# A change to a kernel

A Trainium2 kernel in Tile. Each change is traced through the code before it is run; then its result is given, and at the end why.

## The inputs

From the reference program:

~~~python
D_MODEL = 1024
BATCH = 1
SEQ = 256
DEPTH = 4
CTX_LEN = 256
GRID_W = 64
N_MIXERS = 3
CHUNK = 128
N_RET = (DEPTH + 2) // 3
N_MLSTM = (DEPTH + 1) // 3
N_RWKV = DEPTH // 3
RET_HEADS = 4
RET_DK = D_MODEL // RET_HEADS
RET_QK = RET_HEADS * RET_DK
RET_V = 2 * D_MODEL
RET_DV = RET_V // RET_HEADS
RET_IN = 2 * RET_QK + 2 * RET_V
ROPE_BASE = 10000.0
MLSTM_INNER = 2 * D_MODEL
MLSTM_HEADS = 4
MLSTM_DH = MLSTM_INNER // MLSTM_HEADS
QKV_BLOCK = 4
N_QKV_BLOCKS = MLSTM_INNER // QKV_BLOCK
MLSTM_CONV = 3
RWKV_N = 64
RWKV_HEADS = D_MODEL // RWKV_N
RWKV_DECAY_LORA = 64
RWKV_A_LORA = 64
DEEPNORM_ALPHA = (2.0 * DEPTH) ** 0.25
DEEPNORM_BETA = (8.0 * DEPTH) ** -0.25
LN_EPS = 1e-5
HEAD_NORM_EPS = 1e-6
RWKV_GN_EPS = 64e-5
kernel_name = "hybrid_retnet_mlstm_rwkv7_deepnorm_dit"
~~~

The reference program's inputs, by name, type and shape:

~~~text
x: float32 [1, 256, 1024]
c: float32 [1, 1024]
ctx: float32 [1, 256, 1024]
c_ctx: float32 [1024]
ada_w: float32 [4, 1024, 3072]
ada_b: float32 [4, 3072]
ln_g: float32 [4, 1024]
ln_b: float32 [4, 1024]
ret_w_in: float32 [2, 1024, 6144]
ret_decay: float32 [2, 2, 4]
ret_w_out: float32 [2, 2048, 1024]
ml_w_in: float32 [1, 1024, 4096]
ml_conv_w: float32 [1, 3, 2048]
ml_conv_b: float32 [1, 2048]
ml_w_qkv: float32 [1, 3, 512, 4, 4]
ml_gate_w: float32 [1, 2, 6144, 8]
ml_gate_b: float32 [1, 2, 8]
ml_skip: float32 [1, 2048]
ml_gn_g: float32 [1, 2048]
ml_w_out: float32 [1, 2048, 1024]
rk_mix: float32 [1, 6, 1024]
rk_w_rkvg: float32 [1, 4, 1024, 1024]
rk_w0: float32 [1, 2, 1024]
rk_w1: float32 [1, 2, 1024, 64]
rk_w2: float32 [1, 2, 64, 1024]
rk_a0: float32 [1, 2, 1024]
rk_a1: float32 [1, 2, 1024, 64]
rk_a2: float32 [1, 2, 64, 1024]
rk_k_k: float32 [1, 1024]
rk_k_a: float32 [1, 1024]
rk_r_k: float32 [1, 16, 64]
rk_gn_g: float32 [1, 1024]
rk_gn_b: float32 [1, 1024]
rk_w_out: float32 [1, 1024, 1024]
~~~

## The kernel

This version passes the check below. Parts that the changes do not touch are left out, as marked.

~~~python
from contextlib import ExitStack
import numpy as np
import concourse.bass as bass
import concourse.tile as tile
from concourse import mybir
F32 = mybir.dt.float32
F32R = mybir.dt.float32r
PSUM = bass.MemoryType.PSUM
DRAM = bass.MemoryType.DRAM
ACT = mybir.ActivationFunctionType
OP = mybir.AluOpType
D = 1024
KT = D // 128
T = 512
HALF = 256
ALPHA = (2.0 * 4) ** 0.25
LN_EPS = 1e-5
HEAD_EPS = 1e-6
GN_EPS = 64e-5
CTX, LAT = 0, 1
QSLOTS = dict(q=6, lnsq=2, lnt=2)
FILL = (1, 1, 0, 1, 1, 1, 0)
MSEQ = "Z0 Z2 F0 S0 X Z4 Z3 Z1 Z5 Z7 V0 R0 Z6 A F1 A W0 S1 V1 O0 F2 R1 W1 O1 A S2 V2 A R2 A F3 W2 S3 V3 R3 A W3 O2"
STN, FPM = 12, 2
LNV = (0, 1, 4)
S1, S2, GSTEP = 1, 2, 4
CS, AKN, GN, WN, RBN, KBN = 8, 8, 4, 4, 5, 2
ENG = (0, 0, 1, 1, 1, 0, 0, 0)
EARLY, FIN = 0, 3
TPW = 2, 4, 4
UPS = ()
ORDER = "P0 P1 G0 G1 G2 G3 H0 H1 H2 H3 I0 J0 A0 T0-1 T1-1 T2-1 T3-1"
CS2 = {"th": 2}
RET_SLOTS = dict(v=(8, "vh vl qh sg"), z=(5, "zl"), colb=(1, "colb"), m=(3, "mself mtmp"), p=(1, "p32"), s=(29, ""), lnpart=(1, "lnpart"))
ADA3 = 0, 0, 0, 0, 0, 0, 1, 6
REST = 12, 3, 0, 0
ML_SLOTS = dict(x=(8, "xc"), sd=(7, "sd sq gq gc"), s=(5, ""), w=(5, "xmr W rd dm"), wqk=(2, "wqkh lss ngm"), v=(9, "vh vl xcs szt xm gwt"), wv=(1, "wv"))
M1_SLOTS = dict(z=(12, "zh zl ng"), m=(4, "szr wqkl"), xm=(3, "acc cv Wl colb lnpart rxm"))
def f(ap):
    return ap.bitcast(F32)
class Norm:
# ... lines 42 to 71 left out
    def stats(self):
        net, nc, i, st = self.net, self.net.nc, self.i, self.st
        col = net.pq.tile([128, 6], F32, tag="lncol", bufs=2, name="lncol")
        dm, v, rs = col[:, 0:2], col[:, 4:6], col[:, 2:4]
        part, pc = net.t("lnpart"), net.pt("ps", 4)
        nc.scalar.activation(part, self.sums, ACT.Copy, scale=1.0 / 32)
# ... lines 78 to 83 left out
        ps = net.rows(col[:, 0:4], T)
# ... lines 85 to 106 left out
    def late(self):
        nc = self.net.nc
        for k in range(KT):
            x = self.x[k]
            nc.gpsimd.tensor_tensor(out=x, in0=x, in1=self.rs, op=OP.mult)
            nc.gpsimd.tensor_scalar(out=x, in0=x, scalar1=self.cs[:, 2, k:k + 1], scalar2=self.cs[:, 3, k:k + 1], op0=OP.mult, op1=OP.add)
class Net:
    def __init__(self, es, tc, a, out, nlayers=4):
# ... lines 115 to 125 left out
        c = lambda name, *shape: self.const.tile([128, *shape], F32, name=name)
# ... lines 127 to 142 left out
        self.X = [self.px.tile([128, T], F32, tag=f"x{k}", name=f"x{k}") for k in range(KT)]
# ... lines 144 to 146 left out
    def rsqrt(self, out, x):
        self.nc.gpsimd.tensor_tensor(out=out, in0=x, in1=self.nhalf[:, 0:x.shape[-1]], op=OP.pow)
    def pool(self, es, name, bufs, **kw):
        return es.enter_context(self.tc.tile_pool(name=name, bufs=bufs, **kw))
    def filler(self, n=0):
        if self.fill and FILL[n]:
            self.ada(*self.fill.pop(0))
    def run_late(self):
        for ln in self.late:
            ln.late()
        self.late = []
    def open_pw(self, name, bufs=(3, 4, 4), side="right"):
        self.pw_bufs = bufs
        self.pw_es = ExitStack()
        self.pw = self.pool(self.pw_es, "pw" + name, 3, side=side)
    def open_po(self, name):
        self.po_es = ExitStack()
        self.po = self.pool(self.po_es, "po" + name, 4, space=PSUM)
    def open_slots(self, es, name, groups, side="left"):
        pool = self.pool(es, name, 1, side=side)
        self.groups.update({n: (pool, tag, bufs) for tag, (bufs, names) in groups.items() for n in names.split() + [""] * (tag == "s")})
    def t(self, name, dt=F32, n=512):
        pool, tag, bufs = self.groups.get(name) or self.groups[""]
        t = pool.tile([128, 512], dt, tag=tag, bufs=bufs, name=name)
        return t if n == 512 else t[:, 0:n]
    def q(self, name, n=HALF):
        tag = name if name in QSLOTS else "q"
        t = self.pq.tile([128, HALF], F32, tag=tag, bufs=QSLOTS[tag], name=name)
        return t if n == HALF else t[:, 0:n]
    def new_h(self, i=0):
        if i == 2:
            self.h32 = self.ph.tile([128, KT, 512], F32, tag="A", name="h32")
            return
        self.hA = self.ph.tile([128, KT, 512], F32R, tag="A", name="hA")
        self.hB = self.ph.tile([128, KT, 512], F32R, tag="B", name="hB")
        self.hH = [self.hA[:, k] for k in range(KT)]
        self.hL = [self.hB[:, k] for k in range(KT)]
    def pt(self, tag, n=512):
        pool = self.po if tag == "po" else self.psum
        t = pool.tile([128, 512], F32, tag=tag, name=tag)
        return t if n == 512 else t[:, 0:n]
    def raw(self, src, n):
        t = self.pw.tile([128, 1024], F32, tag="wraw", bufs=self.pw_bufs[0], name="wraw")
        self.nc.sync.dma_start(t.rearrange("p (k n) -> p k n", n=n), src)
        return t
    def split(self, t, n):
        nc = self.nc
        h = self.pw.tile([128, 1024], F32R, tag="wh", bufs=self.pw_bufs[1], name="wh")
        l = self.pw.tile([128, 1024], F32R, tag="wl", bufs=self.pw_bufs[2], name="wl")
        nc.scalar.activation(h, t, ACT.Copy)
        self.nsplit += 1
        (nc.gpsimd if self.nsplit % 4 in self.psplit else nc.vector).tensor_tensor(out=l, in0=t, in1=f(h), op=OP.subtract)
        r = lambda x: x.rearrange("p (k n) -> p k n", n=n)
        return r(h), r(l)
    def unit(self, w, n0, n=256, lo=0, hi=None):
        src = w[:, n0:n0 + n].rearrange("(k p) n -> p k n", p=128)
        out = []
        g = 1024 // n
        for k0 in range(lo, hi or src.shape[1], g):
            h, l = self.split(self.raw(src[:, k0:k0 + g], n), n)
            out += [(h[:, k], l[:, k]) for k in range(g)]
        return out
    def mm3(self, ps, lhs, rhs, start=True, stop=True):
        mm = self.nc.tensor.matmul
        mm(ps, lhs[0], rhs[0], start=start, stop=False)
        mm(ps, lhs[0], rhs[1], start=False, stop=False)
        mm(ps, lhs[1], rhs[0], start=False, stop=stop)
    def proj(self, w, c, lo, hi):
        ps = self.pt("pp", hi - lo)
        s = slice(c * 128, c * 128 + 128)
        for k in range(KT):
            self.mm3(ps, (w[k][0][:, s], w[k][1][:, s]), (self.hH[k][:, lo:hi], self.hL[k][:, lo:hi]), k == 0, k == KT - 1)
        return ps
    def first_proj(self, jobs, by_k=False, po=4):
        out = [self.pt("po" if n < po else "pp", T - lo) for n, (_, _, lo) in enumerate(jobs)]
        if by_k:
# ... lines 223 to 235 left out
    def halves(self, src, h, l, eng=None):
        self.nc.scalar.activation(h, src, ACT.Copy)
        (eng or self.nc.vector).tensor_tensor(out=l, in0=src, in1=f(h), op=OP.subtract)
        return h, l
    def ada(self, i, pieces, nb=4, slots=None):
        nc = self.nc
        if i not in self.mods:
            self.mods[i] = self.const.tile([128, 24, 2], F32, name=f"mod{i}")
        mod = self.mods[i]
        w = self.a["ada_w"]
        raw, cols, bank, small = slots or (self.raw, 1024, lambda: self.pt("ps"), lambda: self.q("adatr"))
# ... lines 247 to 261 left out
    def shift(self, i, k, st):
        return self.mods[i][:, k, st:st + 1]
    def scale1(self, i, k, st):
        return self.mods[i][:, 8 + k, st:st + 1]
    def gate(self, i, k, st):
        return self.mods[i][:, 16 + k, st:st + 1]
    def make_h(self, i, k, st, src, s, b):
        nc = self.nc
        sl = slice(st * HALF, st * HALF + HALF)
        out = self.h32[:, k, sl] if i == 2 else self.q("hfull")
        nc.vector.tensor_scalar(out=out, in0=src, scalar1=s, scalar2=b, op0=OP.mult, op1=OP.add)
        if i != 2:
            h, l = self.hH[k][:, sl], self.hL[k][:, sl]
            nc.scalar.activation(h, out, ACT.Copy)
            (nc.gpsimd if k % 2 else nc.vector).tensor_tensor(out=l, in0=out, in1=f(h), op=OP.subtract)
    def start(self):
        nc = self.nc
        units = self.first = [[], []]
        with ExitStack() as es:
            ps = self.pool(es, "st", 1, side="right")
            def raw(src, n):
                t = ps.tile([128, 1024], F32, tag="raw", bufs=STN, name="raw")
                nc.sync.dma_start(t.rearrange("p (k n) -> p k n", n=n), src)
                return t
# ... lines 286 to 298 left out
    def add_out(self, i, c, st, ps):
        sl = slice(st * HALF, st * HALF + HALF)
        x = self.X[c][:, sl]
        self.nc.vector.scalar_tensor_tensor(out=x, in0=ps, scalar=self.gate(i, c, st), in1=x, op0=OP.mult, op1=OP.add)
# ... lines 303 to 355 left out
    def columns(self, ps, parts):
        for n, (t, x) in enumerate(parts):
            self.nc.tensor.matmul(ps[:, t:t + 1], x, self.ones[:, 0:1], start=n == 0, stop=n == len(parts) - 1)
    def rows(self, col, n, tag="ps"):
        b = self.t("colb", n=n)
        self.nc.vector.tensor_copy(b.rearrange("p (t m) -> p t m", m=128), col.unsqueeze(2).broadcast_to([128, n // 128, 128]))
        ps = self.pt(tag, n)
        for t in range(n // 128):
            self.nc.tensor.matmul(ps[:, t * 128:t * 128 + 128], b[:, t * 128:t * 128 + 128], self.ident, start=True, stop=True)
        return ps
    def rsqrt_rows(self, squares, n, scale, eps, tag="ps"):
        nc = self.nc
        m = n // 128
        col = self.pq.tile([128, 4], F32, tag="col", bufs=2, name="col")[:, 0:m]
        pc = self.pt(tag, m)
        self.columns(pc, [(t, x[:, t * 128:t * 128 + 128]) for x in squares for t in range(m)])
        nc.scalar.activation(col, pc, ACT.Identity, scale=scale, bias=eps)
        self.rsqrt(col, col)
        return self.rows(col, n, tag)
    def retention(self, i, j):
# ... lines 376 to 378 left out
        with ExitStack() as es:
            cst = self.pool(es, f"rc{i}", 1)
            c = lambda name, *shape: cst.tile([128, *shape], F32, name=name)
# ... lines 382 to 399 left out
            def first(h):
                qk, v = self.ret_qk(h, *args), []
                self.ret_v(h, v, 0, w_in)
                return qk, v
# ... lines 404 to 450 left out
    def ret_v(self, h, v, u, w_in):
        w = self.unit(w_in, 2048 + 512 * h + 256 * u)
        o = slice(u * 256, u * 256 + 256)
        for tt in range(4):
            if u == 0:
                v.append((self.t("vh", F32R), self.t("vl", F32R)))
            ps = self.pt("pp", 256)
            s = slice(tt * 128, tt * 128 + 128)
            for k in range(KT):
                self.mm3(ps, (self.hH[k][:, s], self.hL[k][:, s]), w[k], k == 0, k == KT - 1)
            self.halves(ps, v[tt][0][:, o], v[tt][1][:, o])
    def ret_values(self, h, qk, v, w_in, w_out, streams, rope, w384, lg, lgx):
# ... lines 463 to 466 left out
        P = []
        for jt in range(4):
# ... lines 469 to 476 left out
            for st in ([CTX, LAT] if n == T else [LAT]):
                m = mx if jt < 2 and st == LAT else ms
                o = slice(st * HALF - lo, st * HALF - lo + HALF)
                nc.vector.scalar_tensor_tensor(out=p32[:, o], in0=ps[:, o], scalar=1.0 / 16, in1=m[:, u], op0=OP.mult, op1=OP.mult)
# ... lines 481 to 486 left out
        for c in range(4):
            ps = self.pt("po", nq)
            s = slice(c * 128, c * 128 + 128)
            for jt in range(4):
# ... lines 491 to 514 left out
    def mlstm(self, i, j):
        nc, a = self.nc, self.a
        w_in, w_out = a["ml_w_in"][j], a["ml_w_out"][j]
        with ExitStack() as es:
# ... lines 519 to 523 left out
            c = lambda name, *shape: cst.tile(list(shape), F32, name=name)
# ... lines 525 to 533 left out
            def gate_weights(g):
                ps = self.pt("ps")
                for k in range(4):
                    kt = 4 * g + k
                    wt = [t[:, k * 128:k * 128 + 128] for t in gwt[g]]
                    s, s2 = slice(k * 32, k * 32 + 32), slice(128 + k * 32, 160 + k * 32)
                    nc.tensor.matmul(ps[:, s], wt[0], gq[0][:, kt], start=True, stop=False)
                    nc.tensor.matmul(ps[:, s], wt[1], gq[1][:, kt], start=False, stop=True)
                    nc.tensor.matmul(ps[:, s2], wt[2], gq[2][:, kt], start=True, stop=True)
                for n, t in ((0, gcx), (1, gcv)):
                    nc.scalar.activation(t[:, 4 * g:4 * g + 4], ps[:, n * 128:n * 128 + 128].rearrange("p (k n) -> p k n", n=32), ACT.Copy)
            def gate_load(g):
                gwt[g] = [self.t("gwt") for _ in range(3)]
                for x in range(3):
                    nc.sync.dma_start(gwt[g][x].rearrange("p (k n) -> p k n", n=128), a["ml_wT"][x][:, 4 * g:4 * g + 4])
            xcd = self.dram.tile([8, 128, T], F32, name="xcd")
            xm, xc, gwt = [], [], {}
            xmd = self.dram.tile([16, 128, T], F32, name="xmd")
            gps = self.pt("po")
            first = [self.unit(w_in, u * 256) for u in range(2)]
            first = self.first_proj([(w, cc, 0) for w in first for cc in range(2)], po=FPM)
            for u in range(8):
# ... lines 556 to 580 left out
                if u % 2:
                    gate_weights(u // 2)
                    for tiles, g in ((xm, gcv), (xc, gcx)):
                        for q in range(4):
                            kt = 2 * u - 2 + q
                            nc.tensor.matmul(gps[32 * q:32 * q + 32], g[:, kt], tiles[kt], start=u == 1 and tiles is xm,
                                             stop=u == 7 and tiles is xc, tile_position=(0, 32 * q))
            gates, cols = self.ml_gates(gps, sel, gb, cst), None
            sz = [self.dram.tile([128, T], F32, name=f"sz{k}") for k in range(16)]
            xd = [self.dram.tile([128, T], F32, name=f"xe{k}") for k in range(KT)]
# ... lines 591 to 594 left out
            def Z(u):
                nonlocal cols
                w = self.unit(w_in, 2048 + u * 256)
                for cc in range(2):
                    ps = self.proj(w, cc, 0, T)
                    t = self.t("szt")
                    nc.scalar.activation(t, ps, ACT.Silu)
                    nc.sync.dma_start(sz[2 * u + cc], t)
                for _ in range(GSTEP):
                    cols = next(gates, None) or cols
            def F(h):
                nonlocal cols
                for cols in gates:
                    pass
                if h >= 2:
                    for c in range(4):
                        xc[4 * h + c] = self.t("xc")
                        nc.sync.dma_start(xc[4 * h + c], xcd[4 * h + c - 8])
                st["f", h] = self.ml_front(h, xc, cols[0], masks)
            def S(h):
                st["s", h] = self.ml_scores(h, st["f", h], *cols[1:])
            def V(h):
                st["v", h] = self.ml_v(h, xmd)
            def R(h):
                st["r", h] = self.ml_rd(st["s", h][1])
            def W(h):
                st["z", h] = self.ml_values(h, st["s", h][0], st["r", h], st["v", h], gng, sz, xc, skip)
            def O(h):
                self.out_rows(i, w_out, 512 * h, st["z", h], 0, (CTX, LAT))
            def X(_):
                self.X = [self.px.tile([128, T], F32, tag=f"x{k}", name=f"x{k}") for k in range(KT)]
                for k in range(KT):
                    nc.sync.dma_start(self.X[k], xd[k])
            def A(_):
                self.filler()
# ... lines 630 to 633 left out
    def ml_gates(self, gps, sel, gb, cst):
# ... lines 635 to 640 left out
        for n, t in ((0, ig), (1, fg)):
            ps = self.pt("ps")[0:64]
            nc.tensor.matmul(ps, sel[:, n], gs, start=True, stop=True)
            nc.scalar.activation(t, ps, ACT.Identity, bias=gb[:, n:n + 1])
        yield
        lf = yield from self.log_sigmoid_(fg, r)
        B, G = r("B"), r("G")
        def scan(out, x, op, other):
            nc.vector.tensor_tensor_scan(out=out[0:32], data0=other[0:32], data1=x[0:32], initial=0.0, op0=op[0], op1=op[1])
            yield
            init = 0.0
            for s in (slice(0, HALF), slice(HALF, T)):
                rv = lambda t: t[32:64, s][:, ::-1]
                nc.vector.tensor_tensor_scan(out=rv(out), data0=rv(other), data1=rv(x), initial=init, op0=op[0], op1=op[1])
                init = out[32:64, s.start:s.start + 1]
            yield
# ... lines 657 to 662 left out
        dg = self.dram.tile([64, T], F32, name="dg")
        nc.sync.dma_start(dg, G)
        cols = []
        for t, nm in ((ig, "gcol"), (B, "ecol")):
            col = cst.tile([128, 4, 64], F32, name=nm)
            ps = self.pt("ps")
            for jt in range(4):
                nc.tensor.transpose(ps[:, jt * 64:jt * 64 + 64], t[:, jt * 128:jt * 128 + 128], self.ident[0:64, 0:64])
# ... lines 671 to 673 left out
    def ml_front(self, h, xc, dg, masks):
# ... lines 675 to 677 left out
        for n in range(2):
            t = self.t("wt")
            nc.sync.dma_start(t.rearrange("p (k n) -> p k n", n=128), a["ml_wT"][n][:, k0:k0 + 4])
            wt.append(t)
        ps = self.pt("ps")
        for c in range(4):
            s = slice(c * 128, c * 128 + 128)
            nc.tensor.matmul(ps[:, s], wt[1][:, s], wt[0][:, s], start=True, stop=True)
        wqk = self.halves(ps, self.t("wqkh", F32R), self.t("wqkl", F32R))
        if h:
            hA = self.ph.tile([128, KT, 512], F32R, tag="A", name="mA")
            hB = self.ph.tile([128, KT, 512], F32R, tag="B", name="mB")
            xt, ut = ([(t[:, c], t[:, 4 + c]) for c in range(4)] for t in (hA, hB))
        else:
            xt = [(self.t("zh", F32R), self.t("zl", F32R)) for c in range(4)]
            ut = [[self.px.tile([128, T], F32R, tag=f"x{2 * c + n}", name="mu") for n in range(2)] for c in range(4)]
# ... lines 694 to 700 left out
        for c in range(4):
            ps = self.pt("ps")
            s = slice(c * 128, c * 128 + 128)
            self.mm3(ps, [t[:, s] for t in wqk], x[c])
# ... lines 705 to 714 left out
    def ml_scores(self, h, parts, gcol, ecol):
        nc = self.nc
        x, u, ng, ngm = parts
        SD = {}
        for jt in range(4):
# ... lines 720 to 727 left out
            n = T - lo
            ps = self.pt("ps", n)
            s = slice(jt * 128, jt * 128 + 128)
            for c in range(4):
# ... lines 732 to 734 left out
            for d in range(2):
# ... lines 736 to 743 left out
                SD[jt, d] = sd
        pc = self.pt("ps", 8)
        add = lambda o, x, y: nc.gpsimd.tensor_tensor(out=o, in0=x, in1=y, op=OP.add)
        parts = []
# ... lines 748 to 757 left out
        den = self.pq.tile([128, 8], F32, tag="den", bufs=2, name="den")
# ... lines 759 to 764 left out
    def ml_rd(self, den):
        out = []
        for d in range(2):
            r = self.t("rd")
            self.nc.scalar.activation(r, self.rows(den[:, 4 * d:4 * d + 4], T), ACT.Copy)
            out.append(r)
        return out
    def ml_v(self, h, xmd):
# ... lines 773 to 776 left out
        for jt in range(4):
            ps = self.pt("ps")
            xm = self.t("xmr").rearrange("p (k n) -> p k n", n=128)
            nc.sync.dma_start(xm, xmd[k0:k0 + 4, :, jt * 128:jt * 128 + 128].rearrange("k p n -> p k n"))
            for c in range(4):
                s = slice(c * 128, c * 128 + 128)
                nc.tensor.matmul(ps[:, s], xm[:, c], wv[:, s], start=True, stop=True)
            vh, vl = self.t("vh", F32R), self.t("vl", F32R)
            nm = self.pq.tile([128, 1], F32, tag="nm", bufs=4, name="nm")
# ... lines 786 to 791 left out
    def ml_values(self, h, SD, rd, v, gng, sz, xc, skip):
# ... lines 793 to 795 left out
        for c in range(4):
            t = self.t("szr")
            nc.sync.dma_start(t, sz[k0 + c])
            szr.append(t)
        po = [self.pt("po") for _ in range(4)]
        for jt in range(4):
            vh, vl = v[jt]
            lo = 0 if jt < 2 else HALF
            n = T - lo
            W = self.t("W", n=n)
# ... lines 806 to 837 left out
    def spans(jt, d):
        if jt < 2:
            return [slice(jt * 128, T)] if d == 0 else [slice(0, T)] if jt else [slice(0, 128), slice(HALF, T)]
        return [slice(jt * 128, T)] if d == 0 else [slice(HALF, jt * 128 + 128)]
    def rwkv(self, i, j):
        nc, a = self.nc, self.a
        mm = nc.tensor.matmul
        with ExitStack() as es:
            prk = self.pool(es, "rk", 1)
            c = lambda name, *shape: prk.tile([128, *shape], F32, name=name)
            K = {}
# ... lines 849 to 854 left out
            def load(names):
                for nm, _ in names:
                    nc.sync.dma_start(K[nm], a["rk_" + nm])
            def load_rest():
                load(consts[4:])
                nc.vector.tensor_scalar(out=K["ka2"], in0=K["ka"], scalar1=-1.0, scalar2=2.0, op0=OP.mult, op1=OP.add)
                for nm in ("w0", "a0", "rk"):
                    nc.vector.tensor_scalar(out=K[nm], in0=K[nm], scalar1=0.5, scalar2=None, op0=OP.mult)
# ... lines 863 to 868 left out
            B = {nm: self.dram.tile([8, 128, T], F32, name="m" + nm) for nm in ("k", "kk", "r", "g", "z")}
            B["V"] = self.dram.tile([T, D], F32, name="mV")
            xd = [self.dram.tile([128, T], F32, name=f"xd{p}") for p in range(8)]
# ... lines 872 to 887 left out
            with ExitStack() as eo:
                self.groups = {}
                self.open_slots(eo, "ro", dict(s=(10, "")), side="right")
                z = [(self.t("zh", F32R), self.t("zl", F32R)) for _ in range(4)]
                for p, pair in enumerate(z):
                    self.halves(zc[p], *[x[:, 0:HALF] for x in pair], nc.gpsimd)
                    for j, t in last.items():
# ... lines 895 to 898 left out
    def rk_pair(self, tag):
        return [self.t(tag, F32R) for _ in range(2)]
    def rk_project(self, K, B, p1, p0, load_rest):
        nc, a = self.nc, self.a
        mm = nc.tensor.matmul
        cs = lambda name: p0.tile([128, 4, 128], F32, tag="cs", bufs=CS, name=name).rearrange("p q t -> p (q t)")
        h = self.h32
        xx = self.ph.tile([128, KT, 512], F32, tag="B", name="xx")
# ... lines 907 to 934 left out
        def mixed(m, k, sl=slice(0, T)):
            t = self.t("rxm")[:, sl]
            nc.vector.scalar_tensor_tensor(out=t, in0=xx[:, k, sl], scalar=K["mix"][:, m, k:k + 1], in1=h[:, k, sl], op0=OP.mult, op1=OP.add)
            return t
        def mix_split(m, sl=slice(0, T)):
            if sl.start == 0:
                hs = [self.rk_pair("szr") for _ in range(2)]
                for pool, tag, n in ((p0, "AD0", 1024), (p1, "W0", 1536), (p1, "W1", 1536)):
                    t = pool.tile([128, n], F32R, tag=tag, bufs=1, name="xk")
                    hs.append((t[:, 0:512], t[:, 512:1024]))
                hs += [self.rk_pair("zh") for _ in range(3)]
                self.hH, self.hL = zip(*hs)
            for k in range(KT):
                self.halves(mixed(m, k, sl), self.hH[k][:, sl], self.hL[k][:, sl])
        def lora(sl):
            for ps, (m, out, fn), w in zip(lps, loras, lw):
                for k in range(KT):
                    mm(ps[:, sl], w[:, k], mixed(m, k, sl), start=k == 0, stop=k == KT - 1)
                nc.scalar.activation(out[:, sl], ps[:, sl], fn)
        w = a["rk_w_rkvg"]
        loras = (1, K["tw"], ACT.Tanh), (4, K["ta"], ACT.Copy)
        lw = [p0.tile([128, KT, 128], F32, tag=tag, bufs=1, name="lw") for tag in ("LS", "O2")]
# ... lines 957 to 963 left out
        first = self.first_proj([(x, cc, 0) for x in wu for cc in range(2)])
        lps = [self.pt("ps") for _ in loras]
        lora(slice(0, T))
        for u in range(0, 4, 2):
            kk, nps = [], self.pt("ps")
            for p in range(2 * u, 2 * u + 4):
                if u and p % 2 == 0:
                    wk = self.unit(w[1], p * 128)
                ps = self.proj(wk, p % 2, 0, T) if u else first[p]
                t, t2 = cs("kt"), p1.tile([128, 768], F32, tag="AK", bufs=4, name="kkt")[:, 0:512]
# ... lines 974 to 979 left out
                j = 32 * (p % 4)
                mm(nps[j:j + 32], K["hs32"], s, start=True, stop=True, tile_position=(0, j))
            rn = cs("rn")
            nc.scalar.activation(rn, nps, ACT.Sqrt)
            nc.vector.tensor_scalar(out=rn, in0=rn, scalar1=1e-12, scalar2=None, op0=OP.max)
            nc.vector.reciprocal(rn, rn)
            for p in range(2 * u, 2 * u + 4):
                ps = self.pt("ps")
                j = 32 * (p % 4)
                mm(ps, K["hb32"][j:j + 32], rn[j:j + 32], start=True, stop=True, tile_position=(j, 0))
                t = kk[p % 4]
                nc.vector.tensor_tensor(out=t, in0=t, in1=ps, op=OP.mult)
                nc.sync.dma_start(B["kk"][p], t)
        return h, xx
    def rk_rest(self, K, B, xd, h, xx, few, pairs):
# ... lines 995 to 997 left out
        def mix(m):
            hs = []
            for k in range(KT):
                t = self.t("rxm")
                nc.vector.scalar_tensor_tensor(out=t, in0=xx[:, k], scalar=K["mix"][:, m, k:k + 1], in1=h[:, k], op0=OP.mult, op1=OP.add)
                hs.append(self.halves(t, *pairs[m](k)))
            return hs
        def keep(fn, ps, dst):
            for c in range(0, ps.shape[-1], 256):
                ev[0] += 1
                t = few[ev[0] % len(few)]
                nc.scalar.activation(t, ps[:, c:c + 256], fn)
                nc.sync.dma_start(dst[:, c:c + 256], t)
        def by_feature(hs, w, fn, dst):
            for u in range(4):
                wu = self.unit(w, u * 256)
                for cc in range(2):
                    ps = self.pt("pp")
                    s = slice(cc * 128, cc * 128 + 128)
                    for k in range(KT):
                        self.mm3(ps, (wu[k][0][:, s], wu[k][1][:, s]), hs[k], k == 0, k == KT - 1)
                    keep(fn, ps, dst[2 * u + cc])
                    yield
# ... lines 1021 to 1028 left out
        for u in range(4):
            wu = self.unit(w[2], u * 256)
            for tt in range(4):
                ps = self.pt("pp", 256)
                s = slice(tt * 128, tt * 128 + 128)
                for k in range(KT):
# ... lines 1035 to 1040 left out
    def rk_core(self, es, e0, K, B, xd, h, xx, p1, p0):
        nc = self.nc
        mm = nc.tensor.matmul
        pg = self.pool(es, "g2", 1, space=PSUM)
        pool = {}
        tl = lambda tag, n, *shape: pool.get(tag, p1).tile([128, *shape], F32, tag=tag, bufs=n, name=tag)
        def slot(name):
            p, tag, n = pool.get(name) or (p0, "cs", CS)
            return p.tile([128, 4, 128], F32, tag=tag, bufs=n, name=name)
        fin = lambda name: pool["fin"].tile([128, 4, 128], F32, tag="fin", bufs=FIN, name=name)
        bank = lambda tag: self.pt(tag).rearrange("p (q t) -> p q t", q=4)
        two = lambda: pg.tile([128, 4, 256], F32, tag="g2", bufs=2, name="g2")
        copy = lambda o, x: nc.scalar.activation(o, x, ACT.Copy)
        vcopy = lambda o, x: nc.vector.tensor_copy(o, x)
        cat = lambda t: t.rearrange("p h t -> p (h t)")
        class Ring:
            def __init__(self, tiles, init=lambda t: None):
                self.t, self.n, self.init = [], 0, init
                self.more(tiles)
            def more(self, tiles):
                self.t += tiles
                for t in tiles:
                    self.init(t)
            def next(self):
                self.n += 1
                return self.t[(self.n - 1) % len(self.t)]
        zero = lambda t: (nc.gpsimd if ENG[4] else nc.vector).memset(t, 0.0)
        own = lambda p, name, ms, *shape: [p.tile([128, *shape], F32, name=f"{name}{m}") for m in ms]
        few = [self.q(nm) for nm, n in QSLOTS.items() for _ in range(n)]
        f32r = lambda p, tag, n, cols: p.tile([128, cols], F32R, tag=tag, bufs=n, name=tag)
        def spare(k):
            if k < 2:
                return [f32r(p1, "AK", 4, 768)[:, 0:512] for _ in range(2)]
            if k < 5:
                t = f32r(p0, ("AD0", "LS", "O2")[k - 2], 1, 1024)
                return t[:, 0:512], t[:, 512:1024]
            if k < 7:
                return [self.px.tile([128, 512], F32R, tag=f"x{2 * k - 6 + n}", name="xv") for n in range(2)]
            return self.rk_pair("zh")
        pairs = {0: lambda k: self.rk_pair("zh" if k < 6 else "szr"), 3: spare, 5: lambda k: self.rk_pair("zh" if k < 5 or k == 7 else "szr")}
        rest = self.rk_rest(K, B, xd, h, xx, few[8:], pairs)
        first = lambda n: [next(rest, None) for _ in range(n)]
        first(REST[0])
        pa = self.ph.tile([128, 4, 2, 4, 2, 64], F32, tag="A", name="bdA")
        pb = self.ph.tile([128, 8, 4, 2, 64], F32, tag="B", name="bdB")
        rb, rk = Ring([pa[:, m] for m in (0, 1)], zero), Ring([pa[:, m] for m in (2, 3)][:KBN], zero)
        rV, rR = [Ring([pb[:, m] for m in ms], zero) for ms in ((0, 1), (2, 3))]
        M = pb[:, 4:8].rearrange("p u q h t -> p (u q) h t")
        zero(M)
        roff = Ring([t[:, k:k + 128].rearrange("p (q t) -> p q t", q=4) for t in few[:4] for k in (0, 128)])
        rLo = Ring([t.rearrange("p (t b) -> p t b", b=8) for t in few[4:8]])
        rW = Ring([p1.tile([128, 4, 2, 192], F32, tag=f"W{m}", bufs=1, name=f"W{m}") for m in range(2)], lambda t: nc.gpsimd.tensor_copy(
            t[:, :, :, 128:192], K["II"].unsqueeze(1).unsqueeze(1).broadcast_to([128, 4, 2, 64])))
        rRB = Ring([self.px.tile([128, 4, 128], F32, tag=f"x{m}", name=f"RB{m}") for m in range(4)])
        rL = Ring(own(p0, "eL", range(2), 4, 2, 65), lambda t: nc.vector.memset(t[:, :, :, 0:1], 1.0))
        block = lambda tag: p0.tile([128, 32, 32], F32, tag=tag, bufs=1, name=tag)
        rA = Ring([block("AD0")], zero)
        rAK = Ring([p1.tile([128, 4, 192], F32, tag="AK", bufs=4, name="AK") for _ in range(4)])
        S = {}
        Y, bon = {}, {}
        hrk = p1.tile([128, 8, 32], F32, name="hrk")
        for p in range(8):
            nc.vector.tensor_scalar(out=hrk[:, p], in0=K["hs32"], scalar1=K["rk"][:, p:p + 1], scalar2=None, op0=OP.mult)
        c0 = -0.5 * float(np.exp(-0.5))
        E_L, E_B, E_K, E_Y, E_V = [nc.gpsimd if x else nc.vector for x in ENG[:3] + ENG[6:8]]
        qcopy = copy if ENG[5] & 1 else vcopy
        gcopy = copy if ENG[5] & 2 else vcopy
        if ENG[3]:
            vcopy = copy
        chunk = lambda d, s: s if d == 0 else (3 - s if s < 4 else 11 - s)
        def prep(d, s0, hf):
            lo = 64 * min(chunk(d, s0), chunk(d, s0 + 1))
            tok, P = slice(lo, lo + 128), slice(4 * hf, 4 * hf + 4)
            tile_ = lo // 128
            st = lambda t: t.rearrange("p q (s t) -> p q s t", s=2)
            rev = (lambda t: t) if d == 0 else (lambda t: t[:, :, ::-1])
            def load(nm):
                t = slot(nm)
                nc.sync.dma_start(t, B[nm][P, :, tok].rearrange("q p t -> p q t"))
                return t
            kk, k, r_ = load("kk"), load("k"), load("r")
            z = two().rearrange("p (x q) (y t) -> p x (q y) t", x=2, y=2)
            for p in range(4):
                gp = 4 * hf + p
                for x, (w, tt) in enumerate((("w2", "tw"), ("a2", "ta"))):
                    r = slice(64 * (d ^ x), 64 * (d ^ x) + 64)
                    mm(z[:, x, p], K[w][r, gp * 128:gp * 128 + 128], K[tt][r, tok], start=True, stop=True, tile_position=(r.start, 0))
            em, th = slot("em"), slot("th")
            L = em
# ... lines 1130 to 1160 left out
            nc.gpsimd.tensor_tensor(out=kd, in0=kd, in1=r_, op=OP.mult)
            return [dict(d=d, s=s0 + x, hf=hf, ch=chunk(d, s0 + x), W=W[:, :, x], bb=bb[:, x], kb=kb[:, x], Dc=Dc[64:128, :, :, x], P=P, kr=(kd, tile_) if x else None)
                    for x in range(2)]
        def grams1(u, b0, AD):
            d, W = u["d"], u["W"]
            g = two()
            for p in range(4):
                mm(g[:, p, 0:192], cat(u["bb"][:, p]), W[:, p], start=True, stop=True)
            off = u["off"] = roff.next()
            for q in range(4):
                r, half = slice(32 * q, 32 * q + 32), q % 2
                (vcopy if half else copy)(AD[r, :, b0:b0 + 4].rearrange("p t q -> p q t"), g[r, :, 32 * half:32 * half + 32])
            for h in range(2):
                r = slice(64 * h, 64 * h + 32)
                copy(off[r], g[r, :, 32:64])
            t = u["RB"] = rRB.next()
            nc.vector.tensor_tensor(out=t[:, :, 0:64], in0=g[:, :, 64:128], in1=K["mrb"][:, d].unsqueeze(1).broadcast_to([128, 4, 64]), op=OP.mult)
            copy(t[:, :, 64:128], g[:, :, 128:192])
        def grams2(u):
            d, W = u["d"], u["W"]
            g = two()
            for p in range(4):
                mm(g[:, p, 0:192], cat(u["kb"][:, p]), W[:, p], start=True, stop=True)
            if u["kr"]:
                kr, tile_ = u["kr"]
                key, o = (tile_, u["hf"]), g[:, 2:4, 192:256]
                for p in range(4):
                    j = slice(32 * p, 32 * p + 32)
                    mm(o[j], hrk[:, 4 * u["hf"] + p], kr[:, p], start=True, stop=True, tile_position=(0, 32 * p))
                if key not in bon:
                    bon[key] = p1.tile([128, 2, 64], F32, tag="bon", bufs=4, name="bon")
                    copy(bon[key], o)
                else:
                    nc.vector.tensor_tensor(out=bon[key], in0=bon[key], in1=o, op=OP.add)
            t = u["AK"] = rAK.next()
            nc.vector.tensor_tensor(out=t[:, :, 0:128], in0=g[:, :, 0:128], in1=K["mak"][:, d].unsqueeze(1).broadcast_to([128, 4, 128]), op=OP.mult)
            copy(t[:, :, 128:192], g[:, :, 128:192])
        def solve(n, AD):
            LS = p0.tile([128, 1056], F32, tag="LS", bufs=1, name="LS")
# ... lines 1200 to 1210 left out
            A = LS.rearrange("p (k x) -> p k x", x=528)[:, :, 0:512].rearrange("p k (a b) -> p k a b", b=32)
            for s in range(1, 15):
                m = 15 - s
                t = p0.tile([128, 112], F32, tag="sol", bufs=1, name="sol")[:, 0:2 * m * s].rearrange("p (k a b) -> p k a b", k=2, b=s)
# ... lines 1215 to 1221 left out
        def whole(units, O1, O2, los):
            quarters = [(32 * q, slice(32 * q, 32 * q + 32)) for q in range(4)]
            part = lambda name: tl(name, 1, 16, 32)
            wide = lambda: bank("ps").rearrange("p q t -> p (q t)").rearrange("p (b t) -> p b t", t=32)
            ps, Pm = wide(), part("Pm")
            for b in range(16):
                for o, r in quarters:
                    mm(ps[r, b], los[b // 8][r, :, b % 8], O2[r, :, b], start=True, stop=True, tile_position=(o, o))
            nc.vector.tensor_tensor(out=Pm, in0=ps, in1=K["m16"][:, 2].unsqueeze(1).broadcast_to([128, 16, 32]), op=OP.add)
            ps, MT = wide(), part("MT")
            for b in range(16):
                for o, r in quarters:
                    mm(ps[r, b], O1[r, :, b], Pm[r, b], start=True, stop=True, tile_position=(o, o))
            for q, (o, r) in enumerate(quarters):
                (vcopy if q % 2 else copy)(M[r, :, q // 2, 32 * (q % 2):32 * (q % 2) + 32], ps[r])
            ps = wide()
            for b in range(16):
                for o, r in quarters:
                    mm(ps[r, b], Pm[r, b], O1[r, :, b], start=True, stop=True, tile_position=(o, o))
            copy(MT, ps)
            ps, Q = wide(), part("Pm")
            low = [(64 * h, slice(64 * h, 64 * h + 32), 64 * h + 32, slice(64 * h + 32, 64 * h + 64)) for h in range(2)]
            for b in range(16):
                for h, (o, r, o2, r2) in enumerate(low):
                    mm(ps[r2, b], units[b // 4]["off"][r, b % 4], M[r, b, h, 0:32], start=True, stop=True, tile_position=(o, o2))
            for h, (o, r, o2, r2) in enumerate(low):
                (qcopy if h else copy)(Q[r2], ps[r2])
            ps = wide()
            for b in range(16):
                for o, r, o2, r2 in low:
                    mm(ps[r2, b], MT[r2, b], Q[r2, b], start=True, stop=True, tile_position=(o2, o2))
            for h, (o, r, o2, r2) in enumerate(low):
                (qcopy if h else copy)(M[r2, :, h, 0:32], ps[r2])
            for m, u in enumerate(units):
                ps = bank("ps")
                for p in range(4):
                    mm(ps[:, p], cat(M[:, 4 * m + p]), u["RB"][:, p], start=True, stop=True)
                u["G"] = tl("G", GN, 4, 128)
                (gcopy if m % 2 else copy)(u["G"], ps)
        yseen = {}
        def step(u):
            d, s, hf, ch, W, AK, G = u["d"], u["s"], u["hf"], u["ch"], u["W"], u["AK"], u["G"]
            s0 = S[d, hf]
            V = rV.next()
            for h in range(2):
                r = slice(64 * h, 64 * h + 64)
                nc.sync.dma_start(V[r, :, h], B["V"][64 * ch:64 * ch + 64].rearrange("s (p h f) -> s p h f", p=8, h=2)[:, u["P"], h])
            ps = bank("pp")
            for p in range(4):
                mm(ps[0:64, p], AK[:, p, 0:64], cat(V[:, p]), start=True, stop=s == 0)
                if s:
                    mm(ps[0:64, p], W[:, p, 0:64], cat(s0[:, p]), start=False, stop=True)
            R = rR.next()
            for h in range(2):
                (copy if h else vcopy)(R[64 * h:64 * h + 64, :, h], ps[0:64, :, 64 * h:64 * h + 64])
            f_ = bank("pp")
            m = 64 if s == 7 else 128
            for p in range(4):
                mm(f_[0:m, p], AK[:, p, 64:64 + m], cat(V[:, p]), start=True, stop=False)
                if s:
                    mm(f_[0:m, p], W[:, p, 64:64 + m], cat(s0[:, p]), start=False, stop=False)
                mm(f_[0:m, p], G[:, p, 0:m], cat(R[:, p]), start=False, stop=True)
            if s < 7:
                for h in range(2):
                    nc.vector.tensor_tensor(out=s0[64 * h:64 * h + 64, :, h], in0=f_[64:128, :, 64 * h:64 * h + 64],
                                            in1=u["Dc"][:, h].unsqueeze(2).broadcast_to([64, 4, 64]), op=OP.mult)
            key = ch // 2, hf
            if key not in Y:
                Y[key] = pool["Y"].tile([128, 4, 128], F32, tag=f"Y{ch // 2 % 2}{hf}", bufs=1, name="Y")
            y = Y[key][ch % 2 * 64:ch % 2 * 64 + 64]
            yseen[key] = yseen.get(key, ()) + (ch,)
            if yseen[key].count(ch) == 1:
                copy(y, f_[0:64])
            else:
                nc.vector.tensor_tensor(out=y, in0=f_[0:64], in1=y, op=OP.add)
            if len(yseen[key]) == 4:
                finish(*key)
        end = dict(z=[], last={})
        def early():
            e0.close()
            self.open_pw("t", TPW, "left")
            end["units"] = [self.unit(self.a["rk_w_out"][0:512], u * 256) for u in range(4)]
            t = end["z"][0]
            for p in range(8):
                nc.sync.dma_start(few[p], B["z"][p, :, 0:HALF])
            for p in range(4):
                self.halves(few[p], t[:, p, 0, 0:HALF], t[:, p, 1, 0:HALF])
            self.X = [self.px.tile([128, 512], F32, tag=f"x{k}", name=f"x{k}") for k in range(KT)]
            for k in range(KT):
                nc.sync.dma_start(self.X[k], xd[k])
        def finish(j, hf):
# ... lines 1313 to 1324 left out
            v, sg = fin("v"), fin("g")
            nc.sync.dma_start(cat(v), B["V"][tok, 512 * hf:512 * hf + 512])
            nc.sync.dma_start(sg, B["g"][P, :, tok].rearrange("q p t -> p q t"))
            bt = bank("ps")[:, 0, 0:8]
            mm(bt.rearrange("p (q h) -> p q h", h=2), bon[j, hf].rearrange("p s t -> p (s t)"),
               self.ident.rearrange("p (q c) -> p q c", c=32)[:, :, 0:2], start=True, stop=True)
            bc = tl("bc", 2, 8)
            copy(bc, bt)
            v3 = v.rearrange("p q (h j) -> p (q h) j", h=2)
            E_V.tensor_tensor(out=v3, in0=v3, in1=b3(bc), op=OP.mult)
            o, bn = bank("ps"), bank("ps")
            for p in range(4):
                mm(o[:, p], Y[j, hf][:, p], self.ident, start=True, stop=True)
            for p in range(4):
                mm(bn[:, p], v[:, p], self.ident, start=True, stop=True)
            z = fin("z") if j < 2 or not hf else K["w2"][:, 512 * (j - 2):512 * (j - 1)].rearrange("p (q t) -> p q t", q=4)
            for p in range(4):
# ... lines 1342 to 1349 left out
            else:
                if not end["z"]:
                    t = self.ph.tile([128, 4, 2, 512], F32R, tag="A", name="z0")
# ... lines 1353 to 1355 left out
        U, AD, O = {}, {}, {}
        def P(n, d):
            u = prep(d, n // 2 * 2, n % 2)
            U.setdefault(n, [None] * 4)[d::2] = u
            if n == 0:
                first(REST[1 + d])
        def G(n, m):
            if n not in AD:
                AD[n] = rA.next()
            grams1(U[n][m], 4 * m, AD[n])
        def H(n, m):
            grams2(U[n][m])
        def I(n, m):
            O[n] = solve(n, AD[n])
            if n == 0:
                first(99)
                second()
        def J(n, m):
            whole(U[n], *O[n])
        def T(n, m):
            step(U[n][m])
            if n == 7 and m == EARLY:
                early()
        def A(n, m):
            if self.nl > 3:
                self.ada(3, range(ADA3[n - 1] if n else 0, ADA3[n]), 4, (raw, 512, lambda: two().rearrange("p q t -> p (q t)"), lambda: few[8]))
        def second():
# ... lines 1383 to 1392 left out
            rA.more(own(p2, "AD", range(1, 2), 32, 32))
            rAK.more(own(p2, "AK", range(4, AKN), 4, 192))
            for d in range(2):
                for hf in range(2):
                    S[d, hf] = p2.tile([128, 4, 2, 64], F32, name=f"S{d}{hf}")
                    zero(S[d, hf])
        def raw(src, n):
            t = slot("adaw")
            nc.sync.dma_start(cat(t).rearrange("p (k n) -> p k n", n=n), src)
            return cat(t)
        stages = dict(P=P, G=G, H=H, I=I, J=J, T=T, A=A)
        for n in range(-1, 10):
# ... lines 1405 to 1409 left out
    def run(self):
        for i in range(self.nl):
            (self.retention, self.mlstm, self.rwkv)[i % 3](i, i // 3)
        self.m1_es.close()
        self.pw_es.close()
        self.po_es.close()
def host(inp):
# ... lines 1417 to 1436 left out
    rope = np.zeros((128, 2, 2, HALF), np.float32)
    for ci, pos in enumerate((t // 64, t % 64)):
        ang = inv[:, None] * pos[None, :].astype(np.float32)
        rope[0:64, ci, 0] = rope[64:128, ci, 0] = np.cos(ang)
# ... lines 1441 to 1479 left out
    one = lambda x: x.astype(np.float32)
# ... lines 1481 to 1491 left out
def kernel(**inputs):
    import concourse.bacc as bacc
    from concourse.bass_utils import run_bass_kernel_spmd
    arrays = host(inputs)
    nc = bacc.Bacc("TRN2", target_bir_lowering=False, num_devices=1, dynamic_dma_scratch_size=1024)
    a = {k: nc.dram_tensor(k, v.shape, F32, kind="ExternalInput").ap() for k, v in arrays.items()}
    o = {"outT": nc.dram_tensor("outT", (D, HALF), F32, kind="ExternalOutput").ap()}
    with tile.TileContext(nc, schedule_with_timeline_sim=True) as tc, ExitStack() as es:
        Net(es, tc, a, o).run()
    r = run_bass_kernel_spmd(nc, [arrays], core_ids=[0])
    return np.ascontiguousarray(r.results[0]["outT"].T)[None]
~~~

## The check

Each version is built for the chip and then run in the instruction-level simulator with its race detector on. The run must end, and the outputs must be finite and agree with the reference within bounds. A version can fail by a data race, a semaphore race, a deadlock, NaN or inf, wrong values, a read of memory that it has not written, or a refusal by the build. The simulator fills memory that was never written with NaN and refuses most reads of bytes that still belong to an earlier tile. Tile gives a tile its slot at its first write; tiles of one tag take their slots in the order in which the code first writes them, while other ready work may be reordered; a deadlock over slots is found when the kernel is built. The race detector takes semaphore waits and drains, with what follows from them, as order. Queue order serves between TensorE's matmuls and transposes, except in the row-tile case below; on another engine it does not order a compute instruction's write after an earlier compute instruction's read, whatever the distance. It also counts as data races, when nothing orders them, two engines on one PSUM bank and 32-partition quadrant, reads included; two matmuls from different row tiles of one tiling mode into one bank and quadrant; and two Pool instructions in which different Q7 cores both read or both write the same 16 partitions, the cores being counted from each operand's start partition. A wait on an engine's compute instruction covers its earlier compute instructions. Most reads of SBUF or PSUM bytes last written under another tensor's name are refused, padding included.

## Change 1, to the kernel above

~~~diff
--- before.py
+++ after.py
@@ -1098,6 +1098,7 @@
         rAK = Ring([p1.tile([128, 4, 192], F32, tag="AK", bufs=4, name="AK") for _ in range(4)])
         S = {}
         Y, bon = {}, {}
+        heads = [(h, slice(64 * h, 64 * h + 64)) for h in range(2)]
         hrk = p1.tile([128, 8, 32], F32, name="hrk")
         for p in range(8):
             nc.vector.tensor_scalar(out=hrk[:, p], in0=K["hs32"], scalar1=K["rk"][:, p:p + 1], scalar2=None, op0=OP.mult)
@@ -1266,21 +1267,23 @@
             for h in range(2):
                 r = slice(64 * h, 64 * h + 64)
                 nc.sync.dma_start(V[r, :, h], B["V"][64 * ch:64 * ch + 64].rearrange("s (p h f) -> s p h f", p=8, h=2)[:, u["P"], h])
-            ps = bank("pp")
-            for p in range(4):
-                mm(ps[0:64, p], AK[:, p, 0:64], cat(V[:, p]), start=True, stop=s == 0)
-                if s:
-                    mm(ps[0:64, p], W[:, p, 0:64], cat(s0[:, p]), start=False, stop=True)
+            ps = self.pt("pp", 256).rearrange("p (q f) -> p q f", q=4)
+            for n, (x, y) in enumerate(((AK, V), (W, s0))[:2 if s else 1]):
+                for p in range(4):
+                    for h, r in heads:
+                        mm(ps[r, p], x[r, p, 0:64], y[r, p, h], start=n == 0 and p == 0, stop=n == (s > 0) and p == 3, tile_position=(64 * h, 64 * h))
             R = rR.next()
-            for h in range(2):
-                (copy if h else vcopy)(R[64 * h:64 * h + 64, :, h], ps[0:64, :, 64 * h:64 * h + 64])
+            for h, r in heads:
+                (copy if h else vcopy)(R[r, :, h], ps[r])
             f_ = bank("pp")
             m = 64 if s == 7 else 128
             for p in range(4):
-                mm(f_[0:m, p], AK[:, p, 64:64 + m], cat(V[:, p]), start=True, stop=False)
-                if s:
-                    mm(f_[0:m, p], W[:, p, 64:64 + m], cat(s0[:, p]), start=False, stop=False)
-                mm(f_[0:m, p], G[:, p, 0:m], cat(R[:, p]), start=False, stop=True)
+                mm(f_[0:m, p], AK[:, p, 64:64 + m], cat(V[:, p]), start=p == 0, stop=False)
+            for n, (x, c, y) in enumerate(((W, 64, s0), (G, 0, R))[0 if s else 1:]):
+                for p in range(4):
+                    for o in range(0, m, 64):
+                        for h, r in heads:
+                            mm(f_[o:o + 64, p, 64 * h:64 * h + 64], x[r, p, c + o:c + o + 64], y[r, p, h], start=False, stop=n == (s > 0) and p == 3 and h == 1, tile_position=(64 * h, o))
             if s < 7:
                 for h in range(2):
                     nc.vector.tensor_tensor(out=s0[64 * h:64 * h + 64, :, h], in0=f_[64:128, :, 64 * h:64 * h + 64],
~~~

### Trace

1. The hunks, in order.
- Hunk 1 adds `heads = [(0, slice(0, 64)), (1, slice(64, 128))]`. It is a Python list and emits no instruction.
- Hunk 2a: `ps` becomes `self.pt("pp", 256)` viewed as [128, 4, 64]. That is the first 256 fp32 columns of one "pp" bank. The matmuls become 64×64 tiles at positions (0,0) and (64,64), with `start` only for `n == 0 and p == 0`.
- Hunk 2b: the copies into `R[r, :, h]` now read `ps[r]` instead of `ps[0:64, :, 64h:64h+64]`.
- Hunk 2c: the `AK`·`V` matmuls into `f_` keep their full 128-row form, with `start=p == 0`. The `W`·`s0` and `G`·`R` terms become 64-row tiles at positions `(64 * h, o)`, writing `f_[o:o + 64, p, 64h:64h+64]`.
- Pool tags and tile counts are unchanged, and no manual semaphore appears.

2. Layout of the right-hand operands. `V`, `R` and `S` are zeroed at creation: `Ring(..., zero)` and `zero(S[d, hf])`. Afterwards only `[64h:64h+64, :, h]` is written, by the `V[r, :, h]` DMA, the `R` copies and the `s0` update. Each is therefore block-diagonal. In the old full matmul, columns 64h..64h+63 of `cat(V[:, p])` are nonzero only on rows 64h..64h+63. So the old product in those columns equals `x[r, p, ...]`ᵀ · `y[r, p, h]`, which is the term the new code forms.

3. Are the new `ps` operands legal, and the shapes right? For h=0, lhsT is `AK[0:64, p, 0:64]`, rhs is `V[0:64, p, 0]` ([64, 64]), and the output is `ps[0:64, p]` at tile (0,0). For h=1 all three start at partition 64, at tile (64,64). The Trainium skill, "TensorE: Matmul & The Clock Gate", says the row position must match the operands' SBUF start partition and the column position the output's PSUM start partition. Both cases match.

4. Do the `ps` accumulation flags give the right sums? The Trainium skill, "PSUM — Partial Sum Buffer", says `first_mm` clears the written-bits of the whole bank on the quadrants the matmul writes. A matmul without it overwrites where the bit is clear and adds where it is set.
- s=0, n=0 only. At p=0, h=0 starts and clears quadrants 0-1, and h=1 starts and clears quadrants 2-3. At p=1..3 the columns 64..255 have clear bits and are overwritten. `stop` falls on `n == 0`, p=3.
- s=3, a middle trip. n=0 runs as above, then n=1 (`W`, `s0`) adds on columns 0..255, whose bits are all set. `stop` falls on n=1, p=3.
- s=7 is the same as s=3 for `ps`.
The two starts touch disjoint quadrant pairs, so neither clears the other's bits.

5. Do the two row tiles of `ps` share a bank and quadrant? Row tile 0 writes partitions 0-63 only, and row tile 64 writes partitions 64-127 only. They use one bank but different quadrants. The check counts a race only for the same bank and quadrant, so `ps[r, p]` with `tile_position=(64 * h, 64 * h)` closes this.

6. The `R` copies. h=0 calls `vcopy` on `ps[0:64]` and h=1 calls `copy` on `ps[64:128]`. `ENG[3]` is 1, so `vcopy = copy`, and both run on ScalarE one after the other. The shapes are [64, 4, 64] on both sides. All 256 columns on both halves were written in step 4, so the read finds no unwritten bytes. The two copies write disjoint partitions of `R`.

7. The first `f_` loop. For s<7, m=128, and `f_[0:128, p]` covers columns 128p..128p+127. p=0 starts and clears all four quadrants. p=1..3 overwrite and set their bits, so all 512 columns are then set. For s=7, m=64, and only quadrants 0-1 are cleared and written. Later reads at s=7 are `f_[0:64]` only, because `if s < 7` guards the read of `f_[64:128]`.

8. The second `f_` loop, indices. For `W`, c=64: o=0 reads columns 64:128 and o=64 reads columns 128:192, inside the 192 columns of `W[:, p]`. For `G`, c=0: columns 0:64 and 64:128, inside 128. At s=0 the list is sliced `[1:]`, so only `G` runs, with n=0. At s=7, `range(0, 64, 64)` gives o=0 only. Every write lands on set bits and adds. By step 2 the sums equal the old ones. Row position 64h matches the start of `x[r]` and `y[r]`, and column position o matches the start of `f_[o:o + 64]`.

9. The second `f_` loop, row tiles against quadrants. The first `step` call, s=0, runs (n=0, `G`, p=0):
- o=0, h=0: tile (0,0), output partitions 0-63, columns 0..63.
- o=0, h=1: tile (64,0), output partitions 0-63, columns 64..127.
- o=64, h=0: tile (0,64), output partitions 64-127, columns 0..63.
- o=64, h=1: tile (64,64), output partitions 64-127, columns 64..127.
The question is whether the first two are ordered. They are adjacent 64×64 matmuls of one tiling mode, from row tiles 0 and 64. Both write the single bank `f_ = bank("pp")` on quadrants 0 and 1. The columns differ, but the conflict is by bank and quadrant. The Trainium skill, "PSUM — Partial Sum Buffer", quotes AWS that different row tiles cannot access one bank at the same time and that software must synchronise them. It records a measured collision error, or wrong sums, for two such writes into one bank and quadrant. Between these two TensorE instructions, which write one tile, Tile gives queue order only, and the check does not accept queue order across row tiles of one tiling mode in one bank and quadrant. No wait stands between `h=0` and `h=1`: at s=0 the first waits for its half of `R` from ScalarE and the second for the other half. Neither wait covers the neighbouring matmul's completion. The pair is unordered, and it recurs for every p, o, n and s, including s=7 at o=0.

10. Remaining places.
- The `stop` flag sits on p=3, h=1 of the last n, once per o. The flag has no effect on values. The printed lines show no builder rule that refuses it.
- The reads of `f_` by VectorE (the `s0` update and the add of `f_[0:64]` into `y`) and ScalarE (`copy(y, f_[0:64])`) are unchanged. They are on different engines from TensorE, so Tile orders them after the matmuls.
- The write to `s0` follows its reads by the `W` matmuls through Tile's cross-engine dependency.
- PSUM space is unchanged, since `pt` still allocates a full [128, 512] tile. No wait was removed with the old block.
- `prep`, `solve`, `second` and `finish` are partly left out, and nothing here rests on their missing lines.

11. Weighing. Shapes, tile positions, written-bits and arithmetic all hold, so a refusal, NaN or wrong sum in the simulator is unlikely. The `ps` tiles sit on separate quadrants. The `f_` tiles at `(0, o)` and `(64, o)` write one bank and the same quadrants with only queue order between them, on every schedule and from the first `step` call. The forecast is a data race reported as a PSUM bank conflict between row tiles.

Verdict before the run: it fails with a data race (chance of passing: 4 in 100).

### Result

The version failed with a data race.

~~~text
PsumBankConflict: PSUM bank conflict (core 0): PE WRITE(pp_12209) and the earlier PE WRITE(pp_12209) both use PSUM bank 3, partitions 0-31, and nothing orders them: the earlier instruction is PE instruction #6655 and engine PE is only synchronized with PE instructions through #6642. PSUM collision: two Tensor Engine matmuls from different row tiles (stationary operands at SBUF partitions 0 and 64, tiling mode 64x64) write the same PSUM bank quadrant (partitions 0-63 and 0-63) without ordering. The PE array runs different row tiles of one tiling mode concurrently; on trn2 this is NRT error 1004 (PSUM_COLLISION) at 4 or more fp32 columns per matmul and silently wrong sums at 1-2 columns.
Prior Instruction I-12214 :  PE Matmult out=[dt.float32@pp_12209_set:[[512, 64], [1, 64]]] in=[dt.float32@bdB_10493_set+1024:[[4096, 64], [1, 64]], dt.float32@G_11638_set:[[512, 64], [1, 64]]] start_tensor_calc=False stop_tensor_calc=False tile_size=(64, 64) tile_position=(0, 0) 
Current Instruction I-12215 :  PE Matmult out=[dt.float32@pp_12209_set+64:[[512, 64], [1, 64]]] in=[dt.float32@bdB_10493_set+263232:[[4096, 64], [1, 64]], dt.float32@G_11638_set+32768:[[512, 64], [1, 64]]] start_tensor_calc=False stop_tensor_calc=False tile_size=(64, 64) tile_position=(64, 0) 
~~~

## Trying a fix

Step 9 found this fault. I-12214 and I-12215 are the `h=0` and `h=1` tiles of `G`, row tiles 0 and 64, both on bank 3, partitions 0-63; the PE wait reaches #6642, not #6655. A repair must give each row tile its own bank, which keeps the 64×64 tiles; `ps` already separates quadrants.

~~~diff
--- before.py
+++ after.py
@@ -1276,16 +1276,15 @@
             for h, r in heads:
                 (copy if h else vcopy)(R[r, :, h], ps[r])
-            f_ = bank("pp")
+            f_ = [self.pt("pp", 256).rearrange("p (q f) -> p q f", q=4) for _ in heads]
             m = 64 if s == 7 else 128
-            for p in range(4):
-                mm(f_[0:m, p], AK[:, p, 64:64 + m], cat(V[:, p]), start=p == 0, stop=False)
-            for n, (x, c, y) in enumerate(((W, 64, s0), (G, 0, R))[0 if s else 1:]):
+            terms = [(AK, 64, V)] + ([(W, 64, s0)] if s else []) + [(G, 0, R)]
+            for n, (x, c, y) in enumerate(terms):
                 for p in range(4):
                     for o in range(0, m, 64):
                         for h, r in heads:
-                            mm(f_[o:o + 64, p, 64 * h:64 * h + 64], x[r, p, c + o:c + o + 64], y[r, p, h], start=False, stop=n == (s > 0) and p == 3 and h == 1, tile_position=(64 * h, o))
+                            mm(f_[h][o:o + 64, p], x[r, p, c + o:c + o + 64], y[r, p, h], start=n == 0 and p == 0, stop=n == len(terms) - 1 and p == 3, tile_position=(64 * h, o))
             if s < 7:
                 for h in range(2):
-                    nc.vector.tensor_tensor(out=s0[64 * h:64 * h + 64, :, h], in0=f_[64:128, :, 64 * h:64 * h + 64],
+                    nc.vector.tensor_tensor(out=s0[64 * h:64 * h + 64, :, h], in0=f_[h][64:128],
                                             in1=u["Dc"][:, h].unsqueeze(2).broadcast_to([64, 4, 64]), op=OP.mult)
             key = ch // 2, hf
@@ -1294,8 +1293,10 @@
             y = Y[key][ch % 2 * 64:ch % 2 * 64 + 64]
             yseen[key] = yseen.get(key, ()) + (ch,)
-            if yseen[key].count(ch) == 1:
-                copy(y, f_[0:64])
-            else:
-                nc.vector.tensor_tensor(out=y, in0=f_[0:64], in1=y, op=OP.add)
+            for h in range(2):
+                yh = y[:, :, 64 * h:64 * h + 64]
+                if yseen[key].count(ch) == 1:
+                    copy(yh, f_[h][0:64])
+                else:
+                    nc.vector.tensor_tensor(out=yh, in0=f_[h][0:64], in1=yh, op=OP.add)
             if len(yseen[key]) == 4:
                 finish(*key)
~~~

Each bank `f_[h]` now receives only row tile 64h, the `AK` term included, so queue order serves; its starts clear separate quadrant pairs. The new risk is three "pp" tiles per step. The pool's count is not printed, but `first_proj` with `po=FPM` likely holds two. With two slots, `f_[1]` waits for the `R` copies out of `ps`, which need nothing from `f_`, so no cycle forms. A pass is likely. Chance of passing: 87 in 100.

The patched version passed the check.

The run bears out two banks: with `f_[h]` taking only row tile 64h, `AK` term included, the race is gone and outputs agree; it was not run on a chip. This cures the fault and keeps the tiling, but each step takes a third "pp" tile, and the number of "pp" slots, set on lines left out, was guessed. "A repair must give each row tile its own bank" is too strong: contracting all 128 rows, as originally, leaves one row tile.

## Why change 1 failed

The deciding rule comes from the message and the check: two row tiles of one tiling mode may not write one bank and quadrant on queue order alone. Before the change each `f_` matmul contracted over all 128 rows, so there was no second row tile and queue order served.

A chip can meet this fault too. The Trainium skill, "PSUM — Partial Sum Buffer", records error 1004 at four or more fp32 columns, and these matmuls write 64.

The trace in hindsight. Step 9 decided it.

The patched version keeps the `ps` matmuls of steps 3 to 6, which settles them for the check only. Step 5 closed on the checker's bank-and-quadrant rule, while the AWS sentence cited in step 9 names the whole bank. Those diagonal tiles on a chip are not run.

Step 10's remark on `stop` rested on no refusal being printed; the build accepted it. Step 8's operand slices and step 2's block-diagonal argument live on in the patched version and gave outputs that agree with the reference. The mixed form of step 7, full-row `AK` matmuls followed by tiles in the same bank, was never compared with the reference.

To carry over. When a full matmul is split into TensorE tiles, list the row position and output partitions of each tile. Two tiles of one tiling mode with different row positions that write the same PSUM bank and quadrant can collide even on disjoint columns, unless a wait or an explicit drain orders them; queue order does not.
